# A change to a kernel

A Trainium2 kernel in raw Bass for eight cores. Each change is traced through the code before it is run; then its result is given, and at the end why.

## The reference

~~~python
import jax, jax.numpy as jnp
from jax import lax
import numpy as np
D_MODEL = 1024
BATCH = 1
SEQ = 1024
DEPTH = 2
CHUNK = 64
HEAD_DIM = 64
A_HEADS = 8
A_LEFT_CHUNKS = 8
A_MAX_REL = 256
B_Q_HEADS = 8
B_KV_HEADS = 2
B_GROUP = B_Q_HEADS // B_KV_HEADS
B_WINDOW = 128
B_LEFT_CHUNKS = B_WINDOW // CHUNK - 1
ROPE_THETA = 10000.0
RMS_EPS = 1e-6
WIDTH_A = A_HEADS * HEAD_DIM
WIDTH_B = B_Q_HEADS * HEAD_DIM
KV_WIDTH_B = B_KV_HEADS * HEAD_DIM
SPLITS = (WIDTH_A, WIDTH_A, WIDTH_A, WIDTH_A, WIDTH_B, KV_WIDTH_B, KV_WIDTH_B, WIDTH_B, D_MODEL, D_MODEL)
D_IN = sum(SPLITS)
kernel_name = "hybrid_chunked_relbias_swa_sink_gated_merge"
def rmsnorm(x, g):
    xf = x.astype(jnp.float32)
    y = xf * lax.rsqrt(jnp.mean(xf * xf, axis=-1, keepdims=True) + RMS_EPS)
    return (y * g.astype(jnp.float32)).astype(x.dtype)
def rope(t, pos):
    half = t.shape[-1] // 2
    inv_freq = ROPE_THETA ** (-jnp.arange(half, dtype=jnp.float32) / half)
    ang = pos.astype(jnp.float32)[..., None] * inv_freq
    cos = jnp.cos(ang)[:, :, None, :]
    sin = jnp.sin(ang)[:, :, None, :]
    tf = t.astype(jnp.float32)
    t1, t2 = tf[..., :half], tf[..., half:]
    return jnp.concatenate([t1 * cos - t2 * sin, t2 * cos + t1 * sin], axis=-1).astype(t.dtype)
def chunk_band(t, left):
    b, s = t.shape[0], t.shape[1]
    n = s // CHUNK
    tc = t.reshape((b, n, CHUNK) + t.shape[2:])
    tp = jnp.pad(tc, [(0, 0), (left, 0)] + [(0, 0)] * (tc.ndim - 2))
    idx = jnp.arange(n)[:, None] + jnp.arange(left + 1)[None, :]
    band = tp[:, idx]
    return band.reshape((b, n, (left + 1) * CHUNK) + t.shape[2:])
def band_valid(n, left):
    ok = (jnp.arange(n)[:, None] - left + jnp.arange(left + 1)[None, :]) >= 0
    return jnp.repeat(ok, CHUNK, axis=1)
def chunked_relbias_attention(q, k, v, table):
    b, s, h, d = q.shape
    n = s // CHUNK
    band = (A_LEFT_CHUNKS + 1) * CHUNK
    qc = q.reshape(b, n, CHUNK, h, d)
    kb = chunk_band(k, A_LEFT_CHUNKS)
    vb = chunk_band(v, A_LEFT_CHUNKS)
    scores = jnp.einsum('bnqhd,bnkhd->bhnqk', qc, kb, preferred_element_type=jnp.float32) * (d ** -0.5)
    rel = A_LEFT_CHUNKS * CHUNK + jnp.arange(CHUNK)[:, None] - jnp.arange(band)[None, :]
    rel_idx = jnp.clip(rel, -A_MAX_REL, A_MAX_REL) + A_MAX_REL
    bias = table.astype(jnp.float32)[:, rel_idx]
    scores = scores + bias[None, :, None, :, :]
    valid = band_valid(n, A_LEFT_CHUNKS)
    scores = jnp.where(valid[None, None, :, None, :], scores, -jnp.inf)
    p = jax.nn.softmax(scores, axis=-1).astype(v.dtype)
    out = jnp.einsum('bhnqk,bnkhd->bnqhd', p, vb)
    return out.reshape(b, s, h * d)
def sliding_window_sink_gqa(q, k, v, sink):
    b, s, h, d = q.shape
    n = s // CHUNK
    band = (B_LEFT_CHUNKS + 1) * CHUNK
    qc = q.reshape(b, n, CHUNK, B_KV_HEADS, B_GROUP, d)
    kb = chunk_band(k, B_LEFT_CHUNKS)
    vb = chunk_band(v, B_LEFT_CHUNKS)
    scores = jnp.einsum('bnqhgd,bnshd->bhgnqs', qc, kb, preferred_element_type=jnp.float32) * (d ** -0.5)
    valid = band_valid(n, B_LEFT_CHUNKS)
    scores = jnp.where(valid[None, None, None, :, None, :], scores, -jnp.inf)
    sk = sink.astype(jnp.float32).reshape(B_KV_HEADS, B_GROUP)
    sk = jnp.broadcast_to(sk[None, :, :, None, None, None], scores.shape[:-1] + (1,))
    p = jax.nn.softmax(jnp.concatenate([scores, sk], axis=-1), axis=-1)[..., :band].astype(v.dtype)
    out = jnp.einsum('bhgnqs,bnshd->bnqhgd', p, vb)
    return out.reshape(b, s, h * d)
def setup_inputs(seed: int = 0) -> dict:
    key = jax.random.key(seed)
    ks = jax.random.split(key, 10)
    x = jax.random.normal(ks[0], (BATCH, SEQ, D_MODEL), jnp.float32)
    offsets = jax.random.randint(ks[1], (BATCH,), 0, 100000, dtype=jnp.int32)
    positions = offsets[:, None] + jnp.arange(SEQ, dtype=jnp.int32)[None, :]
    norm_g = 1.0 + 0.05 * jax.random.normal(ks[2], (DEPTH, D_MODEL), jnp.float32)
    w_in = jax.random.normal(ks[3], (DEPTH, D_MODEL, D_IN), jnp.float32) * D_MODEL ** -0.5
    rel_bias = 0.5 * jax.random.normal(ks[4], (DEPTH, A_HEADS, 2 * A_MAX_REL + 1), jnp.float32)
    sinks = 0.5 * jax.random.normal(ks[5], (DEPTH, B_Q_HEADS), jnp.float32)
    w_a_out = jax.random.normal(ks[6], (DEPTH, WIDTH_A, D_MODEL), jnp.float32) * WIDTH_A ** -0.5
    w_b_out = jax.random.normal(ks[7], (DEPTH, WIDTH_B, D_MODEL), jnp.float32) * WIDTH_B ** -0.5
    w_out = jax.random.normal(ks[8], (DEPTH, D_MODEL, D_MODEL), jnp.float32) * D_MODEL ** -0.5
    final_g = 1.0 + 0.05 * jax.random.normal(ks[9], (D_MODEL,), jnp.float32)
    return {"x": x, "positions": positions, "norm_g": norm_g, "w_in": w_in,
            "rel_bias": rel_bias, "sinks": sinks, "w_a_out": w_a_out,
            "w_b_out": w_b_out, "w_out": w_out, "final_g": final_g}
def reference(x, positions, norm_g, w_in, rel_bias, sinks, w_a_out, w_b_out, w_out, final_g):
    b, s, _ = x.shape
    split_idx = [int(i) for i in np.cumsum(SPLITS)[:-1]]
    for l in range(DEPTH):
        h = rmsnorm(x, norm_g[l])
        proj = jnp.einsum('bsd,de->bse', h, w_in[l])
        qa, ka, va, za, qb, kb, vb, zb, ga, gb = jnp.split(proj, split_idx, axis=-1)
        ya = chunked_relbias_attention(qa.reshape(b, s, A_HEADS, HEAD_DIM),
                                       ka.reshape(b, s, A_HEADS, HEAD_DIM),
                                       va.reshape(b, s, A_HEADS, HEAD_DIM), rel_bias[l])
        ya = jnp.einsum('bse,ed->bsd', ya * jax.nn.silu(za), w_a_out[l])
        qbr = rope(qb.reshape(b, s, B_Q_HEADS, HEAD_DIM), positions)
        kbr = rope(kb.reshape(b, s, B_KV_HEADS, HEAD_DIM), positions)
        yb = sliding_window_sink_gqa(qbr, kbr, vb.reshape(b, s, B_KV_HEADS, HEAD_DIM), sinks[l])
        yb = jnp.einsum('bse,ed->bsd', yb * jax.nn.silu(zb), w_b_out[l])
        merged = jax.nn.sigmoid(ga) * ya + jax.nn.sigmoid(gb) * yb
        x = x + jnp.einsum('bsd,de->bse', merged, w_out[l])
    return rmsnorm(x, final_g)
_drawn_inputs = setup_inputs
def setup_inputs(seed=0):
    import zlib
    import numpy as np
    out = dict(_drawn_inputs(seed))
    spreads = {}
    factors = {'norm_g': 6.359, 'sinks': 8.0}
    for name, (base, spread) in spreads.items():
        noise = np.random.default_rng([zlib.crc32(name.encode()), seed]).standard_normal(out[name].shape)
        drawn = base * np.exp(spread * noise) if base else spread * noise
        out[name] = __import__('jax').numpy.asarray(drawn.astype(out[name].dtype))
    for name, factor in factors.items():
        out[name] = (out[name] * factor).astype(out[name].dtype)
    return out
~~~

## The kernel

This version passes the check below. Parts that the changes do not touch are left out, as marked.

~~~python
from collections import namedtuple
from contextlib import ExitStack
import concourse.bass as bass
import numpy as np
from concourse import mybir
F32 = mybir.dt.float32
F32R = mybir.dt.float32r
I32 = mybir.dt.int32
ACT = mybir.ActivationFunctionType
ALU = mybir.AluOpType
CORES = 8
P = 128
DEPTH = 2
SEQ = 1024
D = 1024
CHUNK = 64
HD = 64
# ... lines 18 to 23 left out
HALF = HD // 2
# ... lines 25 to 29 left out
KC = D // P
ST = SEQ // P
HP = HEADS // 2
COL = dict(zip(("qA", "kA", "vA", "zA", "qB", "kB", "vB", "zB", "gA", "gB"),
               np.cumsum([0, WIDTH, WIDTH, WIDTH, WIDTH, WIDTH, KVW, KVW, WIDTH, D]).tolist()))
QT = ([3, 4, 5, 6, 7], [7])
KT = ([0, 1, 2, 3, 4, 5, 6, 7], [3, 4, 5, 6, 7])
KBT = ([2, 3, 4, 5, 6, 7], [6, 7])
NQ = [len(q) * P for q in QT]
NA = 3
NB = 5 * P
# ... lines 41 to 47 stand in the diff
EXT = SW + P - 1
# ... lines 49 to 73 left out
GROUP0 = np.cumsum([0] + [len(parts_of(t)) for t in UNITS]).tolist()
# ... lines 75 to 81 stand in the diff
          [("ab", i) for i in range(KC)] + [("out", i) for i in range(KC)]]
NW = len(BLOCKS[0])
W = {(l, *b): l * NW + i for l in range(DEPTH) for i, b in enumerate(BLOCKS[l])}
# ... lines 85 to 87 left out
SLOTS = 8
OUT1 = W[1, "out", 0]
# ... lines 90 to 97 stand in the diff
FORMER, held = {}, {}
for n in range(2 * NW):
    FORMER[n] = held.get(slot(n))
    held[slot(n)] = n
Piece = namedtuple("Piece", "n l kind a b blocks tiles")
PIECES, PN = [], {}
def add_piece(l, kind, a, b, blocks, tiles):
    PN[l, kind, a, b] = len(PIECES)
# ... lines 106 to 111 stand in the diff
def q_pieces(p):
    return [add_piece(0, "Q", p, i, [("qA", p)], [None]) for i in range(2)]
def kv_pieces(l):
    return [add_piece(l, "KV", 0, a, [("kB", 0), ("vB", 0)], [a, a + 1]) for a in KBT[l][::2]]
def qb_pieces(l, half):
    tiles = ([3, 4], [5, 6], [7]) if l == 0 else ([7],)
# ... lines 118 to 132 left out
V_FIRST = [v_pieces(0, 0, HT[0]), None]
# ... lines 134 to 137 left out
spread(0, k_pieces(0, 3) + v_pieces(0, 1, [4, 5, 6, 7]) + q_pieces(3), 20, 27)
QB0 = kv_pieces(0) + qb_pieces(0, 0)
spread(0, QB0[:-1], 28, 36)
# ... lines 141 to 147 stand in the diff
spread(1, k_pieces(1, 1), 0, 0, KC - 1)
# ... lines 149 to 165 left out
        for n, _, c in some:
# ... lines 167 to 195 left out
        for n, c, _ in FILL[l][s]:
# ... lines 197 to 203 left out
LATE0 = 29
LATE1 = W[1, "ab", 0]
BEFORE1 = W[1, "kA", 1]
# ... lines 207 to 219 left out
LOADS1 = W[1, "qA", 2]
for n in range(LOADS1, OUT1):
    LOAD_AT[1].setdefault(max(release_step(n), -1), []).append(n)
# ... lines 223 to 229 stand in the diff
GATE_AT = [{}, {}]
for l in range(DEPTH):
    for b in range(2 * HP):
        z = OUT_AT[PN[0, "Z", b, 1]] if l == 0 else OUT_AT[PN[1, "Z2", b // 2, 0]]
        GATE_AT[l].setdefault(max(z + 1, last_unit(l, b) + LAG_Y), []).append(b)
def build(nc, x, positions, norm_g, weights, rel_bias, sinks, final_g, rope_freq, pad, out):
    ctx = ExitStack()
    with ctx:
        base = (nc.sbuf_base + 1023) // 1024 * 1024 - 512
        def at(name, shape, dt, kb):
            return nc.alloc_sbuf_tensor_at(name, shape, dt, offset=base + int(kb * 1024))
        def sem(name):
            return ctx.enter_context(nc.semaphore(name))
# ... lines 243 to 246 left out
        hTa = [at(f"hTa{i}", [P, KC, NA * P], F32R, 40 + 12 * i) for i in range(2)]
        h_f = [at(f"h_f{i}", [P, KC, NB], F32, 20 * i) for i in range(2)]
# ... lines 249 to 262 stand in the diff
        q1_st = at("q1_st", [P, HEADS, 2, P], F32R, 144)
        v_st = [at("v_st0", [P, ST, 2, 4, HD], F32R, 80), at("v_st1", [P, NB // P, HP, 4, HD], F32R, 156)]
        v_late = [at(f"v_late{i}", [P, 2, 4, HD], F32R, (96, 98, 100, 156)[i]) for i in range(NA + 1)]
# ... lines 266 to 281 left out
        mg = [[at("mg0_hi", [P, KC, NB], F32R, 40), at("mg0_lo", [P, KC, NB], F32R, 88)],
              at("mg1", [P, KC, P], F32, 144)]
# ... lines 284 to 295 left out
        h7 = at("h7", [P, KC, P], F32, 88)
        ident = at("ident", [P, P], F32, 205)
        ones = at("ones", [P, P], F32R, 205.5)
# ... lines 299 to 312 left out
        acc = ctx.enter_context(nc.psum_tensor("acc", [P, 8, 512], F32))
        ext_dram = nc.dram_tensor("ext_dram", [DEPTH * HEADS, EXT + 1], F32, kind="Internal").ap()
        bias_dram = nc.dram_tensor("bias_dram", [DEPTH * HEADS, P, SW], F32, kind="Internal").ap()
        def flat(i):
# ... lines 317 to 338 stand in the diff
        NTH = {n: i for i, n in enumerate(SPLIT_ORDER)}
# ... lines 340 to 343 left out
        def split_done(n):
# ... lines 345 to 352 stand in the diff
        def w_one(n, k):
# ... lines 354 to 360 stand in the diff
            l, i = divmod(n, NW)
            kind, b = BLOCKS[l][i]
            if kind in ("gA", "gB"):
# ... lines 364 to 370 stand in the diff
            if t < NA:
                return [h[:, :, t * P:t * P + P] for h in hTa]
            return [h[:, :, (t - NA) * P:(t - NA + 1) * P] for h in hTb]
# ... lines 374 to 377 left out
        def bank(n):
            return acc[:, 5 + n % 3, :]
# ... lines 380 to 400 left out
        def y_block(l, b):
            if l == 1:
                return y1[:, b, :]
# ... lines 404 to 413 stand in the diff
            return slice(0, NA * P) if x.b == 0 else slice(NA * P + 320 * (x.b - 1), NA * P + 320 * x.b)
# ... lines 415 to 418 left out
        def branch_psum(c, br):
            return acc[:, ((0, 1), (2, 5))[br][c % 2], 0:256]
# ... lines 421 to 427 stand in the diff
        def last_of_head(h):
# ... lines 429 to 435 left out
        def _(sp):
            x_v = x.rearrange("(m p) c -> p m c", p=P)
            def load(n):
                if FORMER[n] is not None:
                    sp.wait_ge(*used(FORMER[n]))
# ... lines 441 to 452 stand in the diff
            def load_bias(h):
                sp.wait_ge(bias_out[0 if h < BIAS_BUFS else 1 if h < HEADS else 2], 16)
                sp.dma_start(bias[h % BIAS_BUFS][:, :], bias_dram[h]).then_inc(bias_in[h % BIAS_BUFS], 16)
# ... lines 456 to 463 stand in the diff
            load_x(0, HT[0][2])
            sp.dma_start(table[:, :], rel_bias.rearrange("l h r -> (l h) r")).then_inc(table_in, 16)
            load_x(0, HT[0][3])
# ... lines 467 to 485 left out
            def steps(l):
                for s in range(STEP0[l], STEPS[l]):
# ... lines 488 to 493 left out
                    for h in range(l * HEADS + BIAS_BUFS, (l + 1) * HEADS):
                        former = last_of_head(h - BIAS_BUFS)
                        if former.i == s:
# ... lines 497 to 514 stand in the diff
            sp.dma_start(g_row[:, :], final_g.to_broadcast([P, D])).then_inc(gain_in, 16)
            for n in range(OUT1 + 4, 2 * NW):
                load(n)
# ... lines 518 to 530 left out
            def split_hi(n):
                if hi_engine(n) == "pool":
                    raw, hi, _ = w_parts(n)
                    pool.wait_ge(*landed(n))
                    pool.tensor_scalar(hi, raw, 1.0, 1.0, ALU.mult, ALU.mult).then_inc(hi_pool, 1)
# ... lines 536 to 620 left out
        def _(pe):
            def mm3(dst, stat, mov, first, last):
                pe.matmul(dst, stat[0], mov[0], start=first, stop=False)
                pe.matmul(dst, stat[0], mov[1], start=False, stop=False)
                return pe.matmul(dst, stat[1], mov[0], start=False, stop=last)
            def h_transposes(l, i):
                pe.wait_ge(xs_done, HT0[l] + i + 1)
# ... lines 628 to 634 stand in the diff
                    mm = pe.transpose(flat(i % 2)[:, k * P:k * P + P], src[:, k * P:k * P + P], ident[:, :])
                mm.then_inc(ht_ps, 1)
            def bank_free(n):
                x, m = PIECES[n], n - 3
# ... lines 639 to 645 stand in the diff
                    pe.wait_ge(z2_out, Z2_NO[m])
                else:
                    pe.wait_ge(g2_out, G2_NO[m])
            def piece(n, first, end):
                x = PIECES[n]
                if first == 0:
                    for w in x.blocks:
                        pe.wait_ge(*(landed(w) if whole(w) else split_done(w)))
                    if whole(x.blocks[0]):
                        pe.wait_ge(h7_set, 1)
                    bank_free(n)
                for c in range(first, end):
                    j, k = divmod(c, KC)
                    if x.tiles[0] is None:
                        mov = k_moving(x) if x.kind == "K" else h_cols(x.b)
                        mm = mm3(bank(n)[:, 0:mov[0].shape[2]], w_one(x.blocks[0], k), [v[:, k, :] for v in mov],
                                 k == 0, k == KC - 1)
                    elif whole(x.blocks[0]):
                        mm = pe.matmul(bank(n)[:, 0:256], h7[:, k, :], whole_pair(x.blocks[0], k), start=k == 0, stop=k == KC - 1)
                    else:
# ... lines 666 to 673 stand in the diff
                x = PIECES[n]
                pe.wait_ge(rope_o, STAGE_NO[n])
                wide = P if x.kind == "KV" else 2 * P
                for cb in range(wide // P):
                    for j in range(len(x.tiles)):
                        mm = pe.transpose(turned(n)[:, cb, j * P:j * P + P],
# ... lines 680 to 722 left out
            def tr(t):
                pe.wait_ge(pr_done, t.g + 1)
                for i, (first, k) in enumerate(parts_of(t)):
# ... lines 726 to 731 left out
                    else:
                        for j in range(2):
                            for u in range(2):
                                mm = pe.transpose(tr_bank(g)[:, (2 * j + u) * P:(2 * j + u + 1) * P],
                                                  s_pair(t)[:, u, j * P:j * P + P], ident[:, :])
                    mm.then_inc(tr_done, 1)
            def av(t):
                pe.wait_ge(pl_done, GROUP0[t.g + 1])
                wait(pe, y_done, t.g)
                if t.which == "A":
                    pe.wait_ge(pj_out, max(OUT_NO[v_piece(t, m)] for m in t.keys))
                    for j, m in enumerate(t.keys):
                        v = v_tile(t.l, t.p // 2, m)[:, t.p % 2, 2 * t.u:2 * t.u + 2, :].rearrange("p i c -> p (i c)")
                        mm = pe.matmul(acc[:, 4, 0:256], v, pt[t.g % 2][:, j, :, :], start=j == 0,
                                       stop=j == len(t.keys) - 1)
                else:
                    for u in range(2):
                        for j, m in enumerate(t.keys):
                            v = vb_st[t.l][:, m - KBT[t.l][0], t.p // 2, 1 - u:3 - u, :].rearrange("p i c -> p (i c)")
                            mm = pe.matmul(acc[:, 4, 256 * u:256 * u + 256], v, ptb[t.g % 2][:, j, :, u, :],
# ... lines 752 to 775 left out
            def gates_and_branches():
# ... lines 777 to 779 left out
                for i in range(KC):
# ... lines 781 to 794 left out
                    for br in range(2):
                        wait(pe, mm_done, 3 * (i - 1) + br + 1)
                        for h in range(2):
                            for k in range(4):
                                mov = [v[:, 4 * br + k, 320 * h:320 * h + 320] for v in yg[0]]
# ... lines 800 to 823 stand in the diff
            for i in range(1, len(HT[0])):
                piece(V_FIRST[0][i], 0, KC)
                if i + 2 < len(HT[0]):
                    h_transposes(0, i + 2)
# ... lines 828 to 840 stand in the diff
            pe.wait_ge(y_done, END[1])
            pe.wait_ge(g2_out, len(G2))
            def merge_transposes(c):
                pe.wait_ge(mm_done, 3 * (KC + c) + 3)
# ... lines 845 to 879 left out
        def _(act):
            copy = ACT.Copy
            n_squares = [0]
            def squares(l, t, c0, cols, part):
                wait(act, sq_done, n_squares[0] - 1)
                n_squares[0] += 1
                act.activation(junk[l][:, n_squares[0] % 2, 0:cols], x_tile(min(l, 1), t)[:, c0:c0 + cols], ACT.Square,
                               accum_out=part_sq[:, l, t, part:part + 1]).then_inc(sq_done, 1)
            def root(i):
                l, tiles, _ = ROOTS[i]
                at_ = slice(tiles[0], tiles[-1] + 1)
                act.wait_ge(ms_done, i + 1)
                act.activation(rms[:, l, at_], ssq[:, l, at_], ACT.Sqrt).then_inc(rt_done, 1)
            def split_hi(n):
                if hi_engine(n) == "act":
                    raw, hi, _ = w_parts(n)
                    act.wait_ge(*landed(n))
                    act.activation(hi, raw, copy).then_inc(hi_act, 1)
            def h_hi(l, i):
                t, no = HT[l][i], HT0[l] + i
                act.wait_ge(ht_ps, no + 1)
                act.activation(h_rows(t)[0], flat(i % 2).rearrange("p (k s) -> p k s", k=KC), copy).then_inc(ht_hi, 1)
            def evac_hi(n):
# ... lines 903 to 907 left out
                if x.kind == "V":
                    if x.l == 0 and x.a == 1 and x.tiles[0] <= NA:
# ... lines 910 to 916 stand in the diff
# ... lines 917 to 1006 left out
            def steps(l):
                units = OF_LAYER[l]
                for s in range(STEP0[l], STEPS[l]):
# ... lines 1010 to 1025 left out
                    for n in SPLIT_AT[l].get(s, ()):
# ... lines 1027 to 1033 stand in the diff
                if step == "sq":
                    act.wait_ge(x_in[HT[0][i]], 16)
# ... lines 1036 to 1041 stand in the diff
                    h_hi(0, i)
                else:
                    evac_hi(V_FIRST[0][i])
            act.wait_ge(tab, TAB_STEPS)
# ... lines 1046 to 1052 left out
            for i in range(KC):
                for br in range(2):
                    act.wait_ge(g_done, 2 * i + br + 1)
                    wait(act, mm_done, 3 * (i - 1) + (1 if br == 0 else 3))
                    act.activation(halves(gate[br][:, :]), (GA, GB)[br], ACT.Tanh, scale=0.5).then_inc(sig_done, 1)
                act.wait_ge(mm_done, 3 * i + 3)
                act.activation(mg[0][0][:, i, :], merged[i % 2][:, :], copy, scale=0.5).then_inc(mg_h, 1)
# ... lines 1060 to 1080 stand in the diff
                act.wait_ge(mt_ps, c + 1)
                act.activation(mg[1][:, 2 * c:2 * c + 2, :], merge_psum(c).rearrange("p (k s) -> p k s", k=2), copy,
                               scale=0.5).then_inc(mg_h, 1)
            act.activation(warm[:, 1:2], warm[:, 0:1], ACT.Sqrt)
# ... lines 1085 to 1091 stand in the diff
            a0, a1 = ang[:, 0, :], ang[:, 1, :]
            tn, tn_i = turns[:, :], turns_i[:, :]
            def angle_step(i):
# ... lines 1095 to 1098 left out
                elif i == 1:
                    ins = dve.tensor_tensor(a0.rearrange("p (m c) -> p m c", m=ST),
# ... lines 1101 to 1129 left out
            def inverse_root(i):
                l, tiles, sq = ROOTS[i]
                at_ = slice(tiles[0], tiles[-1] + 1)
                ms, y, t = ssq[:, l, at_], rstd[:, l, at_], rsq[:, l, at_]
                dve.wait_ge(sq_done, sq)
                dve.tensor_reduce(ms, part_sq[:, l, at_, :], mybir.AxisListType.X, ALU.add).then_inc(ms_in, 1)
                dve.wait_ge(ms_in, i + 1)
                dve.tensor_scalar(ms, ms, 1 / D, EPS, ALU.mult, ALU.add).then_inc(ms_done, 1)
                dve.wait_ge(rt_done, i + 1)
                for j, ins in enumerate((
                        lambda: dve.reciprocal(y, rms[:, l, at_]),
                        lambda: dve.tensor_tensor(t, y, y, ALU.mult),
                        lambda: dve.tensor_tensor(t, t, ms, ALU.mult),
                        lambda: dve.tensor_scalar(t, t, -0.5, 1.5, ALU.mult, ALU.add),
                        lambda: dve.tensor_tensor(y, y, t, ALU.mult))):
                    ins().then_inc(rs_done, 1)
                    dve.wait_ge(rs_done, 5 * i + j + 1)
            def over_rms(l, i):
                t = HT[l][i]
                dst = xs7[:, :] if l == 1 and t == QT[1][0] else x_tile(l, t)
                dve.scalar_tensor_tensor(out=dst, in0=x_tile(l, t), scalar=rstd[:, l, t:t + 1], in1=norm_row[l][:, :],
                                         op0=ALU.mult, op1=ALU.mult).then_inc(xs_done, 1)
            def h_lo(l, i):
                hi, lo = h_rows(HT[l][i])
                dve.wait_ge(ht_hi, HT0[l] + i + 1)
                dve.tensor_tensor(lo, flat(i % 2).rearrange("p (k s) -> p k s", k=KC), hi.bitcast(F32),
                                  ALU.subtract).then_inc(ht_lo, 1)
            def split_lo(n):
                if lo_engine(n) == "dve":
                    raw, hi, lo = w_parts(n)
                    dve.wait_ge(*hi_done(n))
                    dve.tensor_tensor(lo, raw, hi.bitcast(F32), ALU.subtract).then_inc(lo_dve, 1)
            def evac_lo(n):
                x, ps = PIECES[n], bank(n)
# ... lines 1164 to 1170 stand in the diff
                    for u in range(2):
                        k = k_buffer(x)[u]
                        ins = dve.tensor_tensor(k[rows_of(1 - u), cols], ps[rows_of(u), 0:cols.stop - cols.start],
                                                k[rows_of(u), cols].bitcast(F32), ALU.subtract)
                elif x.kind == "Q":
                    cols = slice(320 * x.b, 320 * x.b + 320)
                    for u in range(2):
# ... lines 1178 to 1180 left out
                        ins = dve.tensor_tensor(q[rows_of(1 - u), 0, cols], src, hi, ALU.subtract)
                elif x.kind == "KV":
                    w = len(x.tiles) * P
                    cols = slice((x.tiles[0] - KBT[x.l][0]) * P, (x.tiles[0] - KBT[x.l][0]) * P + w)
                    for u in range(2):
                        src, hi = ps[rows_of(u), 0:w], kb_st[x.l][rows_of(u), u, u, cols].bitcast(F32)
                        dve.tensor_tensor(kb_st[x.l][rows_of(u), u, 1 - u, cols], src, hi, ALU.subtract)
                        ins = dve.tensor_tensor(kb_st[x.l][rows_of(1 - u), u, u, cols], src, hi, ALU.subtract)
# ... lines 1189 to 1299 left out
            def steps(l):
                units = OF_LAYER[l]
                for s in range(STEP0[l], STEPS[l]):
# ... lines 1303 to 1318 left out
                        gating(l, b)
# ... lines 1320 to 1326 stand in the diff
            h_lo(0, 0)
# ... lines 1328 to 1353 left out
            for i in range(KC):
                m = merged[i % 2][:, :]
                for br in range(2):
# ... lines 1357 to 1360 left out
                    dve.scalar_tensor_tensor(out=halves(gate[1][:, :] if br else m), in0=halves(gate[br][:, :]), scalar=1.0,
                                             in1=(BA, BB)[br], op0=ALU.add, op1=ALU.mult).then_inc(mm_done, 1)
                dve.wait_ge(mm_done, 3 * i + 2)
                dve.tensor_tensor(m, m, gate[1][:, :], ALU.add).then_inc(mm_done, 1)
                dve.wait_ge(mg_h, i + 1)
# ... lines 1366 to 1401 stand in the diff
                cols = slice(2 * c, 2 * c + 2)
                for br in range(2):
                    dve.wait_ge(yo_done, 2 * KC + BRANCH_ORDER.index((c, br)) + 1)
# ... lines 1405 to 1409 left out
                dve.tensor_tensor(merged_row[:, cols, :], merged_row[:, cols, :], gate_row[1][:, cols, :],
                                  ALU.add).then_inc(mm_done, 1)
            t = QT[1][0]
            for c in range(4):
# ... lines 1414 to 1420 stand in the diff
                dve.scalar_tensor_tensor(out=y_fin[:, cols], in0=x_tile(1, t)[:, cols], scalar=rstd[:, DEPTH, t:t + 1],
# ... lines 1422 to 1451 left out
~~~

## The check

Each version is built for the chip and then run in the instruction-level simulator with its race detector on. The run must end, and the outputs must be finite and agree with the reference within bounds. A version can fail by a data race, a semaphore race, a deadlock, NaN or inf, wrong values, a read of memory that it has not written, or a refusal by the build. The simulator fills memory that was never written with NaN and refuses most reads of bytes that still belong to an earlier tile.

## Change 1, to the kernel above

~~~diff
--- before.py
+++ after.py
@@ -41,7 +41,7 @@
 HT = ([3, 4, 5, 6, 7, 0, 1, 2], [3, 4, 5, 6, 7])
 HT0 = (0, len(HT[0]))
 ROOTS = [(0, [3], 1), (0, [4], 2), (0, [5], 3), (0, [6, 7], 5), (0, [0, 1, 2], 8),
-         (1, [3, 4, 5], 26), (1, [6, 7], 28), (2, [7], 32)]
+         (1, [3], 14), (1, [4], 15), (1, [5], 16), (1, [6], 17), (1, [7], 18), (2, [7], 22)]
 ROOT1 = 5
 SW = (LEFT["A"] + 1) * P
 TW = 2 * A_MAX_REL + 1
@@ -75,7 +75,7 @@
 BLOCKS = [[("vA", 0), ("vA", 1), ("kA", 0), ("qA", 0), ("kA", 1), ("qA", 1), ("kA", 2), ("qA", 2), ("vA", 2), ("vA", 3),
            ("kA", 3), ("qA", 3), ("kB", 0), ("vB", 0)] + [("qB", i) for i in range(4)] + [("zA", i) for i in range(4)] +
           [("zB", i) for i in range(4)] + [(k, i) for i in range(KC) for k in ("gA", "gB", "ab")] +
-          [("out", i) for i in range(KC)],
+          [("out", i) for i in (2, 3, 0, 1, 4, 5, 6, 7)],
           [("vA", i) for i in range(4)] + [("qA", i) for i in range(4)] + [("kA", i) for i in range(4)] +
           [("kB", 0), ("vB", 0)] + [("qB", i) for i in range(4)] + [("zA", i) for i in range(4)] +
           [("zB", i) for i in range(4)] + [("gA", i) for i in range(KC)] + [("gB", i) for i in range(KC)] +
@@ -90,8 +90,10 @@
 def slot(n):
     if n < 18:
         return n % 4
+    if n < NW - 14:
+        return (2, 3, 4, 5, 0, 1)[(n - 18) % 6]
     if n < NW:
-        return (2, 3, 4, 5, 0, 1)[(n - 18) % 6]
+        return (4, 5, 2, 3, 0, 1, 4, 5, 2, 3, SLOTS + 4, SLOTS + 5, SLOTS + 6, SLOTS + 7)[n - NW + 14]
     if n < OUT1:
         return (n - NW) % SLOTS
     return SLOTS + n - OUT1 if n < OUT1 + 4 else n - OUT1 - 2
@@ -106,6 +108,8 @@
     PIECES.append(Piece(len(PIECES), l, kind, a, b, [W[(l, *x)] for x in blocks], tiles))
     return len(PIECES) - 1
 def v_pieces(l, half, tiles):
+    if l == 1:
+        return [add_piece(1, "V", 0, t, [("vA", i) for i in range(4)], [t]) for t in tiles]
     return [add_piece(l, "V", half, t, [("vA", 2 * half), ("vA", 2 * half + 1)], [t]) for t in tiles]
 def k_pieces(l, p, parts=None):
     return [add_piece(l, "K", p, i, [("kA", p)], [None]) for i in parts or range(3 if l == 0 else 2)]
@@ -141,7 +145,7 @@
 spread(0, QB0[-1:], 37, 37)
 spread(0, qb_pieces(0, 1), 40, 44)
 spread(0, z_pieces(0), 45, 61)
-V_FIRST[1] = [n for t in HT[1] for half in range(2) for n in v_pieces(1, half, [t])]
+V_FIRST[1] = v_pieces(1, None, HT[1])
 QA = [add_piece(1, "QA", half, 0, [("qA", 2 * half), ("qA", 2 * half + 1)], [7]) for half in range(2)]
 spread(1, QA, -2, -2)
 spread(1, k_pieces(1, 0), -1, -1)
@@ -223,7 +227,7 @@
 LOAD_AT[1][12] += range(OUT1, OUT1 + 4)
 BIAS_BUFS = 3
 BRANCH_ORDER = ((0, 0), (1, 0), (0, 1), (1, 1), (2, 0), (2, 1), (3, 0), (3, 1))
-O_UNITS = ([(c, t) for c in range(4) for t in ([3, 4, 5], [6, 7])], [(c, [7]) for c in range(4)])
+O_UNITS = ([(half, [t]) for half in range(2) for t in QT[0]], [(c, [7]) for c in range(4)])
 def last_unit(l, b):
     which, p = "AB"[b // HP], b % HP
     return [t for t in OF_LAYER[l] if t.which == which and t.p == p][-1].i
@@ -249,14 +253,18 @@
         w_hi = at("w_hi", [P, SLOTS, KC, P], F32R, 64)
         w_lo = at("w_lo", [P, SLOTS, KC, P], F32R, 112)
         w_raw = at("w_raw", [P, SLOTS, KC, P], F32, 112)
+        wo_hi = at("wo_hi", [P, 4, KC, P], F32R, 156)
+        wo_lo = at("wo_lo", [P, 4, KC, P], F32R, 172)
+        wo_raw = at("wo_raw", [P, 4, KC, P], F32, 172)
         wx_raw = at("wx_raw", [P, 4, KC, P], F32, 156)
         xt = at("xt", [P, ST, D], F32, 156)
         xr = at("xr", [P, NB // P, D], F32, 136)
         xs7 = at("xs7", [P, D], F32, 108)
-        junk = [at("junk0", [P, 2, D], F32, 128), at("junk1", [P, 2, 256], F32, 60), at("junk2", [P, 2, 256], F32, 102)]
+        junk = [at("junk0", [P, 2, D], F32, 128), at("junk1", [P, 2, 512], F32, 188), at("junk2", [P, 2, 256], F32, 102)]
         table = at("table", [DEPTH * HEADS, TW], F32, 136)
         ext = at("ext", [DEPTH * HEADS, EXT], F32, 141)
-        norm_row = [at("norm_row0", [P, D], F32, 96), at("norm_row1", [P, D], F32, 182)]
+        norm_row = [at("norm_row0", [P, D], F32, 96), at("norm_row1", [P, D], F32, 60)]
+        gain_0 = at("gain_0", [1, D], F32, 104)
         k_st = [[[at(f"k0{q}{u}", [P, SEQ], F32R, (128, 160)[q] + 4 * u) for u in range(2)] for q in range(2)],
                 [[at(f"k1{q}{u}", [P, NB], F32R, 40 + 5 * q + 2.5 * u) for u in range(2)] for q in range(HP)]]
         q_st = [[[at(f"q0{q}{u}", [P, 2, NB], F32R, (136, 168)[q] + 5 * u) for u in range(2)] for q in range(2)]]
@@ -317,22 +325,23 @@
             return acc[:, 2 * i:2 * i + 2, :].rearrange("p b c -> p (b c)")
         x_in = [sem(f"x_in{m}") for m in range(ST)]
         x_res = [sem(f"x_res{m}") for m in range(ST)]
-        w_in = [sem(f"w_in{i}") for i in range(SLOTS + 4)]
+        w_in = [sem(f"w_in{i}") for i in range(SLOTS + 8)]
         bias_in = [sem(f"bias_in{i}") for i in range(BIAS_BUFS)]
         bias_out = [sem(f"bias_out{i}") for i in range(3)]
-        (h7_set, table_in, rope_in, sinks_in, norm_in, pad_in, gain_in, out_s, ext_ready, ext_out, ident_s, tab, tab_act, no_sq,
+        (h7_set, gain_ps, gain_set, table_in, rope_in, sinks_in, norm_in, pad_in, gain_in, out_s, ext_ready, ext_out, ident_s, tab, tab_act, no_sq,
          masks_set, bias_set, hi_act, hi_pool, lo_pool, lo_dve, sq_done, ms_in, ms_done, rt_done, rs_done,
          xs_done, ht_ps, ht_hi, ht_lo, pj_done, pj_hi, pj_out, rope_m, rope_o, rt_ps, vb_hi, z2_tanh, z2_out, g2_out,
          qk_done, sk_done, mx_done, ex_done, ri_done, pr_done, tr_done, ph_done, pl_done, av_done, y_half, y_mid, y_done,
          zy_done, yg_h, yg_l, g_done, sig_done, yo_done, mm_done, mt_ps, mg_h, mg_l, o_done, x_new, fin_y) = [
              sem(n) for n in (
-                 "h7_set table_in rope_in sinks_in norm_in pad_in gain_in out_s ext_ready ext_out ident_s tab tab_act no_sq "
+                 "h7_set gain_ps gain_set table_in rope_in sinks_in norm_in pad_in gain_in out_s ext_ready ext_out ident_s tab tab_act no_sq "
                  "masks_set bias_set hi_act hi_pool lo_pool lo_dve sq_done ms_in ms_done rt_done rs_done "
                  "xs_done ht_ps ht_hi ht_lo pj_done pj_hi pj_out rope_m rope_o rt_ps vb_hi z2_tanh z2_out g2_out "
                  "qk_done sk_done mx_done ex_done ri_done pr_done tr_done ph_done pl_done av_done y_half y_mid y_done "
                  "zy_done yg_h yg_l g_done sig_done yo_done mm_done mt_ps mg_h mg_l o_done x_new fin_y").split()]
+        OUT0_LATE = range(NW - 4, NW)
         def hi_engine(n):
-            return "act" if n <= 1 or (n >= BEFORE1 and n % 2) else "pool"
+            return "act" if n <= 1 or n in OUT0_LATE or (n >= BEFORE1 and n % 2) else "pool"
         def lo_engine(n):
             return "dve" if n <= 1 or (n >= BEFORE1 and n % 2) else "pool"
         SPLIT_ORDER = [n for n in range(BEFORE1) if not whole(n)] + [n for s in sorted(SPLIT_AT[1]) for n in SPLIT_AT[1][s]]
@@ -345,8 +354,11 @@
             return {"dve": lo_dve, "pool": lo_pool}[lo_engine(n)], so_far(lo_engine, n)
         def landed(n):
             return w_in[slot(n)], 16 * sum(slot(a) == slot(n) for a in range(n + 1))
-        def w_pair(n, k):
-            return [w[:, slot(n):slot(n) + 2, k, :] for w in (w_hi, w_lo)]
+        def w_side(n, count, k):
+            s = slot(n)
+            if s < SLOTS:
+                return [w[:, s:s + count, k, :] for w in (w_hi, w_lo)]
+            return [w[:, 0:count, k, :] for w in (wo_hi, wo_lo)]
         def whole_pair(n, k):
             s = slot(n)
             return w_raw[:, s:s + 2, k, :] if s < SLOTS else wx_raw[:, s - SLOTS:s - SLOTS + 2, k, :]
@@ -354,7 +366,9 @@
             return [w[:, slot(n), k, :] for w in (w_hi, w_lo)]
         def w_parts(n):
             s = slot(n)
-            return w_raw[:, s], w_hi[:, s], w_lo[:, s]
+            if s < SLOTS:
+                return w_raw[:, s], w_hi[:, s], w_lo[:, s]
+            return [w[:, s - SLOTS - 4] for w in (wo_raw, wo_hi, wo_lo)]
         def used(n):
             if n in LAST_PIECE:
                 return pj_done, LAST_PIECE[n] + 1
@@ -364,7 +378,7 @@
                 return g_done, 2 * b + (kind == "gB") + 1
             if kind == "ab":
                 return yo_done, 2 * b + 2 if l == 0 else 2 * KC + BRANCH_ORDER.index((b // 2, 1)) + 1
-            return o_done, max(f for f, u in enumerate(O_UNITS[0]) if u[0] == b // 2) + 1
+            return o_done, max(f for f, u in enumerate(O_UNITS[0]) if u[0] == b // 4) + 1
         def x_tile(l, t):
             return xt[:, (t - NA) % ST, :] if l == 0 else xr[:, t - NA, :]
         def h_rows(t):
@@ -404,10 +418,10 @@
             return ya[:, b, :] if b < HP else yb[:, b - HP, :]
         def v_tile(l, half, t):
             if l == 1:
-                return v_st[1][:, t - NA, 2 * half:2 * half + 2]
+                return v_st[1][:, t - NA]
             return v_late[t] if half == 1 and t <= NA else v_st[0][:, t]
         def v_piece(t, m):
-            return PN[t.l, "V", t.p // 2, m]
+            return PN[t.l, "V", t.p // 2 if t.l == 0 else 0, m]
         def k_cols(x):
             if x.l == 1:
                 return slice(320 * x.b, 320 * x.b + 320)
@@ -421,7 +435,7 @@
         def merge_psum(c):
             return acc[:, 3 + c % 2, 0:256]
         def o_psum(l, f):
-            return flat(f % 4) if l == 0 else acc[:, (6, 7, 0, 1)[f], :]
+            return acc[:, ((0, 1, 6, 7, 5, 4, 6, 7, 5, 4), (6, 7, 0, 1))[l][f], :]
         GA, BA, GB, BB = [acc[:, 2 * i:2 * i + 2, 0:320] for i in (0, 1, 3, 2)]
         BIAS_HEADS = DEPTH * HEADS
         A_UNITS = [t for t in UNITS if t.which == "A"]
@@ -441,12 +455,13 @@
                 elif n >= OUT1:
                     sp.wait_ge(av_done, OF_LAYER[1][FIRST_B[1]].g)
                 elif n >= NW:
-                    sp.wait_ge(o_done, len(O_UNITS[0]))
                     sp.wait_ge(ht_ps, HT0[1] + 2)
+                elif n >= NW - 4:
+                    sp.wait_ge(yo_done, 2 * KC)
                 elif n >= 18:
                     sp.wait_ge(av_done, OF_LAYER[0][FIRST_B[0]].g)
                 s = slot(n)
-                raw = w_raw[:, s] if s < SLOTS else wx_raw[:, s - SLOTS]
+                raw = w_raw[:, s] if s < SLOTS else wx_raw[:, s - SLOTS] if s < SLOTS + 4 else wo_raw[:, s - SLOTS - 4]
                 sp.dma_start(raw, weights[n // NW, block_id(n)]).then_inc(w_in[slot(n)], 16)
             def load_x(l, t):
                 sp.dma_start(x_tile(l, t), x_v[:, t, :]).then_inc((x_in, x_res)[l][t], 16)
@@ -456,8 +471,8 @@
             def bias_rows(i, first, end):
                 src = bass.AP(ext_dram.tensor, first * (EXT + 1) + P - 1, [[EXT + 1, end - first], [-1, P], [1, SW]])
                 sp.dma_start(bias_dram[first:end], src).then_inc(bias_out[i], 16)
+            sp.dma_start(gain_0[:, :], norm_g[0:1]).then_inc(norm_in, 16)
             load_x(0, HT[0][0])
-            sp.dma_start(norm_row[0][:, :], norm_g[0:1].to_broadcast([P, D])).then_inc(norm_in, 16)
             load(0)
             load(1)
             load_x(0, HT[0][1])
@@ -497,18 +512,24 @@
                             sp.wait_ge(mx_done, former.g + 1)
                             load_bias(h)
             steps(0)
-            for n in range(LATE0, NW - 2):
+            for n in range(LATE0, NW - 4):
                 load(n)
-                if n == LATE0 + 8:
-                    sp.wait_ge(yg_l, 2 * HP)
-                    sp.dma_start(norm_row[1][:, :], norm_g[1:2].to_broadcast([P, D])).then_inc(norm_in, 16)
             sp.wait_ge(yo_done, 2 * KC)
-            for t in QT[0]:
+            for i, t in enumerate(QT[0]):
                 load_x(1, t)
+                if i in (1, 2):
+                    load(NW - 6 + 2 * i)
+                    load(NW - 5 + 2 * i)
+            load(NW)
+            load(NW + 1)
             sp.wait_ge(mg_l, KC)
+            sp.dma_start(norm_row[1][:, :], norm_g[1:2].to_broadcast([P, D])).then_inc(norm_in, 16)
+            for n in range(NW + 2, NW + 6):
+                load(n)
+            sp.wait_ge(sq_done, 18)
             for h in range(HEADS, HEADS + BIAS_BUFS):
                 load_bias(h)
-            for n in range(NW - 2, LOADS1):
+            for n in range(NW + 6, LOADS1):
                 load(n)
             steps(1)
             sp.wait_ge(qk_done, END[1])
@@ -628,7 +649,7 @@
                 if i >= 2:
                     pe.wait_ge(ht_lo, HT0[l] + i - 1)
                 elif l == 1:
-                    pe.wait_ge(x_new, 5 + i)
+                    pe.wait_ge(x_new, 2)
                 t = HT[l][i]
                 src = xs7[:, :] if l == 1 and t == QT[1][0] else x_tile(l, t)
                 for k in range(KC):
@@ -639,7 +660,7 @@
                 if m < 0:
                     return
                 if PIECES[m].l != x.l:
-                    pe.wait_ge(x_new, 7 if n % 3 == 0 else 8)
+                    pe.wait_ge(x_new, (9, 7, 8)[n % 3])
                 elif m in OUT_NO:
                     pe.wait_ge(pj_out, OUT_NO[m])
                 elif m in Z2_NO:
@@ -666,8 +687,9 @@
                         t = x.tiles[j]
                         if c == 0 and x.kind == "V" and n in V_FIRST[x.l]:
                             pe.wait_ge(ht_lo, HT0[x.l] + HT[x.l].index(t) + 1)
-                        mm = mm3(bank(n)[:, 256 * j:256 * j + 256], [v[:, k, :] for v in h_rows(t)],
-                                 w_pair(x.blocks[0], k), k == 0, k == KC - 1)
+                        wide = P * len(x.blocks)
+                        mm = mm3(bank(n)[:, wide * j:wide * j + wide], [v[:, k, :] for v in h_rows(t)],
+                                 w_side(x.blocks[0], len(x.blocks), k), k == 0, k == KC - 1)
                 if end == KC * len(x.tiles):
                     mm.then_inc(pj_done, 1)
             def turn(n):
@@ -800,24 +822,36 @@
                                 mm = mm3((BA, BB)[br][:, h, :], w_one(n, 4 * br + k), mov, k == 0, k == 3)
                         mm.then_inc(yo_done, 1)
             def out_products():
-                for f, (c, tiles) in enumerate(O_UNITS[0]):
-                    n = W[0, "out", 2 * c]
-                    pe.wait_ge(*split_done(n))
-                    pe.wait_ge(*split_done(n + 1))
-                    if f < 4:
-                        pe.wait_ge(*((sig_done, 2 * 7 + 1) if f == 0 else (mm_done, 3 * 7 + (1 if f == 1 else 2))))
+                for f, (half, (t,)) in enumerate(O_UNITS[0]):
+                    if f % 5 == 0:
+                        for i in range(4):
+                            pe.wait_ge(*split_done(W[0, "out", 4 * half + i]))
+                    if f < 6:
+                        pe.wait_ge(*((sig_done, 2 * 7 + 1 + f // 2) if f < 4 else (mm_done, 3 * 7 + 2)))
                     else:
                         pe.wait_ge(x_new, f - 3)
-                    for j, t in enumerate(tiles):
-                        rows = slice((t - NA) * P, (t - NA + 1) * P)
-                        for k in range(KC):
-                            if f == 0 and j == 0:
-                                pe.wait_ge(mg_l, k + 1)
-                            mm = mm3(o_psum(0, f)[:, 256 * j:256 * j + 256], [v[:, k, rows] for v in mg[0]], w_pair(n, k),
-                                     k == 0, k == KC - 1)
+                    rows = slice((t - NA) * P, (t - NA + 1) * P)
+                    for k in range(KC):
+                        if f == 0:
+                            pe.wait_ge(mg_l, k + 1)
+                        mm = mm3(o_psum(0, f), [v[:, k, rows] for v in mg[0]], w_side(W[0, "out", 4 * half], 4, k),
+                                 k == 0, k == KC - 1)
                     mm.then_inc(o_done, 1)
+                    if f >= 6:
+                        h_transposes(1, f - 6)
+            def keep_busy(times):
+                for _ in range(times):
+                    pe.matmul(acc[:, 7, 0:P], ident[:, :], ident[:, :], start=True, stop=True)
             pe.wait_ge(ident_s, 2)
+            keep_busy(6)
+            pe.wait_ge(masks_set, 1)
+            pe.wait_ge(norm_in, 16)
+            for h in range(2):
+                mm = pe.matmul(acc[:, 5 + h, :], ones[0:1, :].bitcast(F32), gain_0[:, 512 * h:512 * h + 512], start=True, stop=True)
+            mm.then_inc(gain_ps, 1)
+            keep_busy(4)
             h_transposes(0, 0)
+            keep_busy(12)
             piece(V_FIRST[0][0], 0, KC)
             h_transposes(0, 1)
             h_transposes(0, 2)
@@ -828,13 +862,10 @@
             steps(0)
             gates_and_branches()
             out_products()
-            h_transposes(1, 0)
-            h_transposes(1, 1)
-            for i in range(len(HT[1])):
-                for half in range(2):
-                    piece(V_FIRST[1][2 * i + half], 0, KC)
-                if i + 2 < len(HT[1]):
-                    h_transposes(1, i + 2)
+            for i, n in enumerate(V_FIRST[1]):
+                if i == 1:
+                    h_transposes(1, 4)
+                piece(n, 0, KC)
             steps(1)
             pe.wait_ge(mx_done, END[1])
             pe.wait_ge(pl_done, GROUP0[END[1]])
@@ -910,7 +941,7 @@
                         act.wait_ge(tab_act, 2)
                     elif x.l == 0 and x.a == 1:
                         act.wait_ge(av_done, last_of_pair(0, "A", 1).g + 1)
-                    src = ps[:, 0:256].rearrange("p (j u c) -> p j u c", j=2, u=2)
+                    src = ps[:, 0:P * len(x.blocks)].rearrange("p (j u c) -> p j u c", u=2, c=HD)
                     ins = act.activation(v_tile(x.l, x.a, x.tiles[0])[:, :, 0:4:3, :], src, copy)
                 elif x.kind == "K":
                     if x.l == 0 and x.a >= 2:
@@ -1027,7 +1058,7 @@
                         split_hi(n)
             act.wait_ge(no_sq, 1)
             act.activation(warm[:, 1:2], warm[:, 0:1], ACT.Sqrt)
-            for step, i in (("sq", 0), ("root", 0), ("w", 0), ("w", 1), ("hi", 0), ("sq", 1), ("root", 1), ("sq", 2),
+            for step, i in (("sq", 0), ("root", 0), ("gain", 0), ("w", 0), ("w", 1), ("hi", 0), ("sq", 1), ("root", 1), ("sq", 2),
                             ("root", 2), ("hi", 1), ("v", 0), ("sq", 3), ("sq", 4), ("root", 3), ("hi", 2), ("sq", 5),
                             ("v", 1), ("sq", 6), ("hi", 3), ("sq", 7), ("root", 4), ("v", 2), ("hi", 4), ("v", 3),
                             ("hi", 5), ("v", 4), ("hi", 6), ("v", 5), ("hi", 7), ("v", 6), ("v", 7)):
@@ -1036,6 +1067,9 @@
                     squares(0, HT[0][i], 0, D, 0)
                 elif step == "root":
                     root(i)
+                elif step == "gain":
+                    act.wait_ge(gain_ps, 1)
+                    act.activation(norm_row[0][:, :], acc[:, 5:7, :].rearrange("p b c -> p (b c)"), copy).then_inc(gain_set, 1)
                 elif step == "w":
                     split_hi(i)
                 elif step == "hi":
@@ -1060,21 +1094,18 @@
             act.activation(warm[:, 1:2], warm[:, 0:1], ACT.Sqrt)
             for f, (c, tiles) in enumerate(O_UNITS[0]):
                 act.wait_ge(x_new, f + 1)
-                for t in tiles:
-                    squares(1, t, 256 * c, 256, c)
-                if f == 6:
-                    root(ROOT1)
-            h_hi(1, 0)
-            root(ROOT1 + 1)
-            v1 = [("hi", 1)]
-            for i in range(len(HT[1])):
-                v1 += [("v", 2 * i), ("v", 2 * i + 1)] + ([("hi", i + 2)] if i + 2 < len(HT[1]) else [])
-            for step, i in v1:
-                if step == "hi":
-                    h_hi(1, i)
-                else:
-                    evac_hi(V_FIRST[1][i])
-                if (step, i) == ("hi", 4):
+                squares(1, tiles[0], 512 * c, 512, c)
+                if f in (2, 3):
+                    split_hi(NW - 8 + 2 * f)
+                    split_hi(NW - 7 + 2 * f)
+                if f >= 5:
+                    root(ROOT1 + f - 5)
+                if f >= 6:
+                    h_hi(1, f - 6)
+            for i, n in enumerate(V_FIRST[1]):
+                evac_hi(n)
+                if i == 0:
+                    h_hi(1, 4)
                     act.activation(warm[:, 1:2], warm[:, 0:1], ACT.Exp)
             steps(1)
             for c in range(4):
@@ -1085,7 +1116,7 @@
             for c in range(4):
                 act.wait_ge(x_new, len(O_UNITS[0]) + c + 1)
                 squares(2, QT[1][0], 256 * c, 256, c)
-            root(ROOT1 + 2)
+            root(ROOT1 + 5)
         @block.vector
         def _(dve):
             n_steps = [0]
@@ -1164,7 +1195,8 @@
                 dve.wait_ge(pj_hi, OUT_NO[n])
                 if x.kind == "V":
                     v = v_tile(x.l, x.a, x.tiles[0])
-                    ins = dve.tensor_tensor(v[:, :, 1:3, :], ps[:, 0:256].rearrange("p (j u c) -> p j u c", j=2, u=2),
+                    ins = dve.tensor_tensor(v[:, :, 1:3, :],
+                                            ps[:, 0:P * len(x.blocks)].rearrange("p (j u c) -> p j u c", u=2, c=HD),
                                             v[:, :, 0:4:3, :].bitcast(F32), ALU.subtract)
                 elif x.kind == "K":
                     cols = k_cols(x)
@@ -1320,7 +1352,7 @@
                     for n in SPLIT_AT[l].get(s, ()):
                         split_lo(n)
             inverse_root(0)
-            dve.wait_ge(norm_in, 16)
+            dve.wait_ge(gain_set, 1)
             over_rms(0, 0)
             split_lo(0)
             split_lo(1)
@@ -1366,36 +1398,26 @@
                 dve.scalar_tensor_tensor(out=mg[0][1][:, i, :], in0=m, scalar=0.5, in1=mg[0][0][:, i, :].bitcast(F32),
                                          op0=ALU.mult, op1=ALU.subtract).then_inc(mg_l, 1)
             def residual(f):
-                c, tiles = O_UNITS[0][f]
-                if f < 2:
-                    for t in tiles:
-                        dve.wait_ge(x_res[t], 16)
+                half, (t,) = O_UNITS[0][f]
+                if half == 0:
+                    dve.wait_ge(x_res[t], 16)
                 dve.wait_ge(o_done, f + 1)
-                a = tiles[0] - NA
-                xv = xr[:, a:a + len(tiles), 256 * c:256 * c + 256]
-                dve.tensor_tensor(xv, o_psum(0, f)[:, 0:256 * len(tiles)].rearrange("p (m c) -> p m c", c=256), xv,
-                                  ALU.add).then_inc(x_new, 1)
-            for f in range(7):
+                xv = xr[:, t - NA, 512 * half:512 * half + 512]
+                dve.tensor_tensor(xv, o_psum(0, f), xv, ALU.add).then_inc(x_new, 1)
+            for f in range(5):
                 residual(f)
             dve.wait_ge(norm_in, 32)
-            inverse_root(ROOT1)
-            over_rms(1, 0)
-            residual(7)
-            over_rms(1, 1)
-            over_rms(1, 2)
-            h_lo(1, 0)
-            inverse_root(ROOT1 + 1)
-            over_rms(1, 3)
-            h_lo(1, 1)
             for i in range(len(HT[1])):
-                if i == 1:
-                    over_rms(1, 4)
-                for half in range(2):
-                    evac_lo(V_FIRST[1][2 * i + half])
-                if i + 2 < len(HT[1]):
-                    h_lo(1, i + 2)
-                if HT[1][min(i + 2, len(HT[1]) - 1)] == QT[1][0] and i + 2 < len(HT[1]):
-                    dve.tensor_copy(h7[:, :, :], flat((i + 2) % 2).rearrange("p (k s) -> p k s", k=KC)).then_inc(h7_set, 1)
+                residual(5 + i)
+                inverse_root(ROOT1 + i)
+                over_rms(1, i)
+                if i > 0:
+                    h_lo(1, i - 1)
+            for i, n in enumerate(V_FIRST[1]):
+                evac_lo(n)
+                if i == 0:
+                    h_lo(1, 4)
+                    dve.tensor_copy(h7[:, :, :], flat(4 % 2).rearrange("p (k s) -> p k s", k=KC)).then_inc(h7_set, 1)
             steps(1)
             dve.wait_ge(g2_out, len(G2))
             for c in range(4):
@@ -1414,7 +1436,7 @@
                 dve.wait_ge(o_done, len(O_UNITS[0]) + c + 1)
                 xv = x_tile(1, t)[:, 256 * c:256 * c + 256]
                 dve.tensor_tensor(xv, o_psum(1, c)[:, 0:256], xv, ALU.add).then_inc(x_new, 1)
-            inverse_root(ROOT1 + 2)
+            inverse_root(ROOT1 + 5)
             dve.wait_ge(gain_in, 16)
             for half in range(2):
                 cols = slice(half * D // 2, (half + 1) * D // 2)
~~~

### Trace

1. Hunks in order.
 - ROOTS: one root per layer-1 tile, with new `sq_done` targets.
 - BLOCKS: layer-0 `out` order becomes 2,3,0,1,4..7.
 - `slot`: new tail for the last 14 layer-0 blocks, adding slots 12..15.
 - `v_pieces`/`V_FIRST[1]`: one 4-block piece per tile.
 - O_UNITS: ten units (half, tile).
 - Buffers: `wo_*` at 156..188, `junk1` 188..192, `norm_row1` 60..64, `gain_0` 104..108.
 - Semaphores: `gain_ps`, `gain_set`; `w_in` grows to 16. `hi_engine` gives late out blocks to ACT.
 - `w_side`, `w_parts`, `used`, `v_tile`, `v_piece`, `o_psum`: indexing.
 - SP: load waits and order, gain DMA.
 - PE: transpose waits, `bank_free`, wide pieces, `out_products`, `keep_busy`, gain matmul.
 - ACT and DVE: new evacuation shapes, interleaved squares, roots and residuals.

2. Slots. NW = 58. Blocks 44..57 take 4,5,2,3,0,1,4,5,2,3,12,13,14,15. Block 50 is out 2, 51 is out 3, 52 is out 0, 53 is out 1, so out 0..3 sit in slots 2,3,4,5. `w_side(W[0,"out",0],4,k)` starts at slot 2 and reads exactly those, in order. Half 1 starts at block 54, slot 12, and reads `wo_*[:, 0:4]`. `w_in` has SLOTS+8 = 16 entries. This holds.

3. Reuse of slots. Block 50 follows 44 (gA 6, `g_done` 13), 51 follows 45 (`g_done` 14), 52 follows 46 (ab 6, `yo_done` 14), 53 follows 47 (`g_done` 15). Blocks 60..63 follow out 0..3, and `used` gives last f with half 0 = 4, so `o_done` 5. Blocks 58 and 59 follow 48 and 49: `g_done` 16, `yo_done` 16. All are reachable while SP holds no needed later load.

4. The `o_done` wait for loads at n >= NW is removed. Could w_hi slots 6 and 7 (88..96) be split over `mg0_lo` (88..108) while f = 8, 9 read it? LOADS1 = W[1,"qA",2] = 64, so blocks 64 and 65 load only in `steps(1)`, after `sp.wait_ge(sq_done, 18)`. Square 18 waits `x_new` 10, hence `o_done` 10. The products are finished by then.

5. Late splits. SP loads 54,55 at i=1 and 56,57 at i=2; ACT splits 54,55 at f=2 and 56,57 at f=3, matching SPLIT_ORDER. ACT at f=2 needs `x_new` 3, which needs only half-0 weights. PE first needs 54..57 at f=5. No cycle appears. `wo_hi` overlaps `v_st1` (156..176), but ACT writes V only after `pj_done` of a piece queued behind f=9, and matmuls complete in program order. Whether gate or merged buffers lie in 172..188 is on unprinted lines.

6. PSUM of out products. Banks are 0,1,6,7,5,4,6,7,5,4. GA holds 0,1 (`sig_done` 15), GB 6,7 (`sig_done` 16), BB 4,5 (`mm_done` 23): the waits `15 + f//2` and 23 match. f=6 reuses bank 6 from f=2 and waits `x_new` 3; f=9 reuses bank 4 from f=5 and waits 6. `bank_free` uses (9,7,8) for banks 5,6,7, whose last units are f=8,6,7. `h_transposes(1,0)` into banks 0,1 waits `x_new` 2, units 0 and 1. No bank is overtaken.

7. The interleaved chain, run by hand. DVE i=0: residual 5, root 5 (`sq_done` 14 = 8+6), `over_rms(1,0)`. PE f=6 then transposes tile 3. ACT f=6: squares, root 6, `h_hi(1,0)`. DVE i=1: residual 6, root 6, rms, then `h_lo(1,0)`. PE f=8 transposes with `ht_lo` 9, already given. The last: f=9 with `ht_lo` 10, then i=4 transposes before V piece 1 with `ht_lo` 11 from `h_lo(1,2)` in the DVE loop. ACT does `evac_hi(V0)` then `h_hi(1,4)`, DVE the same order. No deadlock.

8. Squares now fill parts 0 and 1 of layer 1, while `inverse_root` reduces all parts. The initialiser behind `no_sq` is left out; layer 0 already fills only part 0. Its extent for layer 1 is not shown, so this stays open.

9. Gain start. The matmul has K=1, both operands on partition 0, 512 fp32 columns per bank (5 and 6). ACT copies them, `gain_set` lets DVE do `over_rms(0,0)`, and `h_transposes(0,0)` waits `xs_done` 1, so piece 0 cannot overwrite bank 5 early. `keep_busy` writes bank 7, with nothing reading it. `ones` being covered by `masks_set` 1 is on an unprinted line. `norm_in` 32 follows the second DMA, sent after `mg_l`; the two increments do not mix.

10. V shapes. Layer 1: ps has 512 columns, viewed as j=4, u=2, c=64. `v_tile` returned `v_st[1][:, t - NA, 2 * half:2 * half + 2]`, shape [P,2,4,64]; it now returns `v_st[1][:, t - NA]`, shape [P,4,4,64]. Evacuation writes `v[:, :, 0:4:3, :]` and `v[:, :, 1:3, :]`: all four pairs, correct.

11. Do the readers agree? In `av`, untouched by the diff: `v = v_tile(t.l, t.p // 2, m)[:, t.p % 2, 2 * t.u:2 * t.u + 2, :]`. The second argument is now ignored for l = 1. p=0 reads pair 0, p=1 pair 1; p=2 reads index 0 (formerly 2*1+0 = 2), p=3 reads index 1 (formerly 3). Layer 1 branch A therefore multiplies the probabilities of heads 4..7 by the values of heads 0..3. Step 10's "correct" applies to the write side only.

12. Does anything stop this reaching the output? The operand is in bounds, written and ordered: `v_piece` gives PN[1,"V",0,m], the piece that wrote all four pairs, and `pj_out` covers it. So there is no NaN, race or refusal, only a finite wrong value. Half of `ya` for tile 7 in layer 1 goes through `w_a_out` and `w_out` into the residual, a change of the order of the branch itself, far above rounding.

13. Weighing. The head mix-up in `av` is certain on every schedule. The open points (extent of the zeroing behind `no_sq`, tenants of 172..188 and 62..64, the writer of `ones`) rest on unprinted lines and show no fault. Forecast: the run ends, outputs are finite, and they differ from the reference beyond the bounds.

Verdict before the run: it gives wrong values (chance of passing: 3 in 100).

### Result

The version gave wrong values.

~~~text
output 0 (1, 1024, 1024): relative error 5.045e-01 (under 2e-2 is asked for); farthest at (0, 261, 371): 0.9909021258354187 for -2.0366082191467285
~~~

## Trying a fix

Step 11 found this fault, in `av`. The message fits it: a finite relative error of 5.045e-01, farthest at (0, 261, 371). For layer 1 `v_tile` ignores its `half` argument, so the reader must index with `t.p`; layer 0 keeps `t.p % 2`.

~~~diff
--- before.py
+++ after.py
@@ -764,5 +764,6 @@
                     pe.wait_ge(pj_out, max(OUT_NO[v_piece(t, m)] for m in t.keys))
                     for j, m in enumerate(t.keys):
-                        v = v_tile(t.l, t.p // 2, m)[:, t.p % 2, 2 * t.u:2 * t.u + 2, :].rearrange("p i c -> p (i c)")
+                        pair = t.p % 2 if t.l == 0 else t.p
+                        v = v_tile(t.l, t.p // 2, m)[:, pair, 2 * t.u:2 * t.u + 2, :].rearrange("p i c -> p (i c)")
                         mm = pe.matmul(acc[:, 4, 0:256], v, pt[t.g % 2][:, j, :, :], start=j == 0,
                                        stop=j == len(t.keys) - 1)
~~~

Pairs 0 to 3 of `v_st[1]` are each read by their own `t.p`, inside the HP entries that the evacuation writes and `v_piece` waits for. Layer 0 is unchanged, and so are counts and space. The risk is a second value fault that the large error hid, such as an ordered overwrite on left-out lines. The finite output already speaks against unset square parts, so a pass is likely. Chance of passing: 88 in 100.

The patched version passed the check.

The pass confirms that the reader's index was the whole of what this check rejected; it was not run on a chip. The patch cures the fault: `pair` selects 0 to 3 in layer 1 and `t.p % 2` in layer 0. It adds no wait and gives up no part of the change. No other printed reader of `v_tile` needs mending; the change's other hunks were run only together with this one.

## Why change 1 failed

A view and the index applied to it form one address, so when a helper stops adding an offset to its view, every index that relied on that offset must supply it itself. Before the change, the slice `2 * half:2 * half + 2` in `v_tile` supplied the offset 2 for p = 2 and 3, and that protected the line in `av`. A chip would be harmed too, since the access pattern itself names the wrong columns (not run on a chip).

The trace in hindsight. The forecast was right. Step 11 decided it, by setting the new four-pair return against the untouched index; step 12 showed why the result is finite. Steps 5, 8 and 9 left doubts on unprinted lines: tenants of 172..188, the extent of the zeroing behind `no_sq`, and the writer of `ones`. The patched version differs from the failing one only in the pair index of `av`, so in the simulator none of these trips the check; for the chip that is not shown.

To carry over. When a helper such as `v_tile` returns a wider view and begins to ignore an argument, check every caller's index for each value, here p = 0 to 3, on the read side as well as the write side.
